# A change to a kernel

A Trainium2 kernel in Tile. Each change is traced through the code before it is run; then its result is given, and at the end why.

## The inputs

From the reference program:

~~~python
D_MODEL = 1024
BATCH = 1
SEQ = 1024
DEPTH = 1
HEAD_DIM = 64
A_HEADS = 8
B_HEADS = 8
IDX_HEADS = 8
IDX_DIM = 64
DILATED_PATTERNS = ((128, 1), (512, 4), (2048, 16))
TOPK_MAX = 256
D_A = A_HEADS * HEAD_DIM
D_B = B_HEADS * HEAD_DIM
D_FF = ((8 * D_MODEL + 767) // 768) * 256
ROPE_THETA = 10000.0
RMS_EPS = 1e-6
BLOCK = 128
ATTN_SCALE = HEAD_DIM ** -0.5
IDX_SCALE = (IDX_DIM ** -0.5) * (IDX_HEADS ** -0.5)
IN_SPLITS = (D_A, D_A, D_A, D_B, HEAD_DIM, HEAD_DIM, IDX_HEADS * IDX_DIM, IDX_DIM, IDX_HEADS, D_MODEL, D_MODEL)
IN_OFFSETS = tuple(int(o) for o in np.cumsum(IN_SPLITS)[:-1])
D_IN = int(sum(IN_SPLITS))
MLA_HEADS = 4
MLA_NOPE = 128
MLA_ROPE = 64
MLA_V = 128
Q_LORA = D_MODEL // 4
KV_LORA = D_MODEL // 8
MLA_QK = MLA_NOPE + MLA_ROPE
MLA_WIDTH = MLA_HEADS * MLA_V
DIFF_HEADS = 4
DIFF_D = 64
DIFF_V = 2 * DIFF_D
DIFF_QK_WIDTH = DIFF_HEADS * 2 * DIFF_D
DIFF_WIDTH = DIFF_HEADS * DIFF_V
MIX_WIDTH = MLA_WIDTH + DIFF_WIDTH
D_FF_2 = 4 * D_MODEL
def setup_inputs(seed=0):
    out = dict(first_inputs(seed))
    for name, value in second_inputs(seed + 1).items():
        if name != "x":
            out[name + "_2"] = value
    return out
def setup_inputs(seed=0):
    import zlib
    import numpy as np
    out = dict(_drawn_inputs(seed))
    spreads = {}
    factors = {'norm_mix': 4.861,
     'norm_ffn': 2.951,
     'attn_norm_w_2': 2.816,
     'q_a_norm_w_2': 8.0,
     'kv_a_norm_w_2': 8.0,
     'mla_q_norm_w_2': 8.0,
     'mla_k_norm_w_2': 8.0,
     'diff_q_norm_w_2': 5.674,
     'diff_k_norm_w_2': 6.226,
     'diff_out_norm_w_2': 41.178,
     'mlp_norm_w_2': 9.195}
    for name, (base, spread) in spreads.items():
        noise = np.random.default_rng([zlib.crc32(name.encode()), seed]).standard_normal(out[name].shape)
        drawn = base * np.exp(spread * noise) if base else spread * noise
        out[name] = __import__('jax').numpy.asarray(drawn.astype(out[name].dtype))
    for name, factor in factors.items():
        out[name] = (out[name] * factor).astype(out[name].dtype)
    return out
~~~

## The kernel

This version passes the check below. Parts that the changes do not touch are left out, as marked.

~~~python
import math
from contextlib import ExitStack
import numpy as np
import concourse.bass as bass
import concourse.tile as tile
from concourse import mybir
from concourse.masks import make_identity
F32 = mybir.dt.float32
F32R = mybir.dt.float32r
BF16 = mybir.dt.bfloat16
I32 = mybir.dt.int32
AF = mybir.ActivationFunctionType
ALU = mybir.AluOpType
AX = mybir.AxisListType
P = 128
T = 1024
NT = T // P
D = 1024
KD = D // P
# ... lines 20 to 25 left out
IDX_SCALE = (64 ** -0.5) * (8 ** -0.5)
MLA_SCALE = 192 ** -0.5
LAM_INIT = 0.8 - 0.6 * math.exp(0.0)
FF_GROUPS = [(0, D_FF // P % 4)] + [(c, 4) for c in range(D_FF // P % 4, D_FF // P, 4)]
# ... lines 30 to 48 stand in the diff
SKIP = 76
NGB = 0
MS = lambda nc: nc.gpsimd
YD = lambda h, j: True
def _tiles(w, cols=None):
    if cols is not None:
# ... lines 55 to 57 left out
    per = max(1, KD // kc)
# ... lines 59 to 61 left out
def _down_tiles(w, groups):
    out = []
    for c0, n in groups:
        out.append(_tiles(w[c0 * P:(c0 + n) * P]))
    return np.ascontiguousarray(np.concatenate(out, axis=0))
# ... lines 67 to 80 left out
def _angles():
    f32 = np.float32
    inv = (10000.0 ** (-np.arange(32) / 32.0)).astype(f32)
    ang = (np.arange(T, dtype=f32)[:, None] * inv[None, :]).astype(np.float64)
    return np.cos(ang).T.astype(f32), np.sin(ang).T.astype(f32)
def _buckets():
    rel = np.arange(-1023, 1024)
    n = np.abs(rel)
    edge = np.array([8 * 2 ** (i / 2) for i in range(1, 8)])
    large = 8 + np.sum(n[:, None] >= np.ceil(edge - 1e-9)[None, :], axis=1)
    return np.where(rel > 0, 16, 0) + np.where(n < 8, n, np.minimum(large, 15))
def _constants():
    f32 = np.float32
    cos, sin = _angles()
    c = {}
# ... lines 96 to 102 stand in the diff
    mult = ((dist <= 128).astype(int) + ((dist % 4 == 0) & (dist <= 512))
            + ((dist % 16 == 0) & (dist <= 2048)))
# ... lines 105 to 112 stand in the diff
    c["sel4"] = sel4
    selk = np.zeros((P, 1), f32)
    selk[0::2] = 1.0
    c["selk"] = selk
    sel2 = np.zeros((P, 2), f32)
# ... lines 118 to 121 left out
def prepare(inp):
    a = {k: np.asarray(v) for k, v in inp.items()}
    o = dict(_constants())
    o["xT"] = np.ascontiguousarray(a["x"][0].T.reshape(KD, P, T))
    w = a["w_in"][0]
    pair = np.arange(32)
    kx = np.concatenate([np.stack([2048 + pair + 32 * z, 2688 + pair + 32 * z], 1).reshape(-1)
                         for z in range(2)])
    cols = np.concatenate([kx, _rope_cols(2176, 8), _rope_cols(0, 8), _rope_cols(512, 8),
                           _rope_cols(1536, 8), np.arange(2760, 4808)])
    o["w_in"] = _tiles(w, cols)
    o["w_vw"] = np.ascontiguousarray(
        np.concatenate([w[:, 2112:2176], w[:, 2752:2760]], 1).reshape(KD, P, 72).transpose(1, 0, 2)
        .reshape(P, KD * 72))
# ... lines 136 to 144 left out
    kr = np.concatenate([np.repeat(384 + 32 * z + pair, 2) for z in range(2)])
    inter = np.stack([np.arange(64), 64 + np.arange(64)], 1).reshape(-1)
    dqk = np.concatenate([448 + c * P + inter for c in range(8)])
    o["w2_in"] = _tiles(w, np.concatenate([np.arange(0, 384), kr, dqk]))
    o["w2_dv"] = _v_tiles(w[:, 1472:1984])
    uq = a["w_uq_2"][0]
    nope = np.concatenate([h * 192 + np.arange(128) for h in range(4)])
    rope = _rope_cols(0, 4, width=192, off=128)
    o["w2_uq"] = _tiles(uq, nope)
    o["w2_uqr"] = np.ascontiguousarray(
        uq[:, rope].reshape(2, P, 2, P).transpose(1, 2, 0, 3).reshape(P, 512))
# ... lines 156 to 185 left out
class Core:
    def __init__(self, ctx, tc):
        self.tc, self.nc, self.ctx = tc, tc.nc, ctx
        self.const = ctx.enter_context(tc.tile_pool(name="const", bufs=1))
        self.wpool = ctx.enter_context(tc.tile_pool(name="wpool", bufs=2))
# ... lines 191 to 201 left out
    def load_const(self, src, shape, name, dtype=F32):
# ... lines 203 to 217 left out
    def load_w(self, src, n=T, eng=None, raw=None, pool=None, tag=None):
        nc = self.nc
        if pool is None:
            raw = self.wpool.tile([P, T], F32, name="w_raw", tag="wr")[:, :n]
            hi = self.wpool.tile([P, T], F32R, name="w_hi", tag="wh")[:, :n]
            lo = self.wpool.tile([P, T], F32R, name="w_lo", tag="wl")[:, :n]
        else:
            raw = raw[:, :n]
# ... lines 226 to 231 left out
    def split(self, hi, lo, src, scale=None, eng=None):
        nc = self.nc
        if scale is None:
            nc.scalar.activation(hi, src, AF.Copy)
            (eng or nc.vector).tensor_sub(lo, src, hi.bitcast(F32))
        else:
            nc.scalar.activation(hi, src, AF.Copy, scale=scale)
            nc.vector.scalar_tensor_tensor(lo, src, scale, hi.bitcast(F32),
                                           op0=ALU.mult, op1=ALU.subtract)
    def gemm_steps(self, ps, terms, m=P, halves=(0, 1), start=True, stop=True):
        nc = self.nc
        last = len(terms) - 1
# ... lines 244 to 253 left out
    def gemm(self, ps, terms, m=P, halves=(0, 1)):
        for _ in self.gemm_steps(ps, terms, m, halves):
# ... lines 256 to 259 left out
        ps = self.g()
        for _ in self.chunk_steps(ps, src, xs):
            pass
        return ps
    def chunk_steps(self, ps, src, xs):
        hi, lo = self.load_w(src) if isinstance(src, bass.AP) else src
        return self.gemm_steps(ps, [(hi[:, k * P:(k + 1) * P], lo[:, k * P:(k + 1) * P], *xs[k])
                                    for k in range(KD)])
    def v_weights(self, src, blk):
        return [self.load_w(src[blk * 2 + kh]) for kh in range(2)]
    def v_steps(self, ws, blk, xs, after):
        nc = self.nc
        for half in range(2):
            ps = self.g()
            for i in range(4):
                o = ps[:, i * 256:(i + 1) * 256]
                tk = slice((half * 4 + i) * P, (half * 4 + i + 1) * P)
                for k in range(KD):
                    hi, lo = ws[k // 4]
                    c = slice((k % 4) * 256, (k % 4 + 1) * 256)
# ... lines 280 to 284 left out
                    nc.tensor.matmul(o, xh[:, tk], lo[:, c], start=False, stop=(k == KD - 1))
                    yield
            after(blk, half, ps)
    def rsqrt_cols(self, out, src, scale=None):
        nc = self.nc
        n = src.shape[-1]
        v = self.small.tile([P, n], F32, name="rs_v", tag="rs_v")
        a = self.small.tile([P, n], F32, name="rs_a", tag="rs_a")
        if scale is None:
            v = src
        else:
            nc.vector.tensor_scalar(v, src, scale, EPS, op0=ALU.mult, op1=ALU.add)
# ... lines 297 to 302 left out
    def col_sums(self, terms, m=1, tag="t"):
        ps = self.bank(tag)
        for t in range(terms[0][0].shape[-1] // P):
            for i, (sq, sel) in enumerate(terms):
                self.nc.tensor.matmul(ps[:, t * m:(t + 1) * m], sq[:, t * P:(t + 1) * P],
# ... lines 308 to 314 stand in the diff
        for i, sq in enumerate(sqs):
# ... lines 316 to 326 stand in the diff
        n = terms[0][0].shape[-1] // P
        for t in range(n):
            for i, (b, sel) in enumerate(terms):
                for j in range(3):
# ... lines 331 to 333 left out
    def spread(self, cols, m=P, tag="o", halves=(0, 1)):
        for n in halves:
# ... lines 336 to 338 left out
            yield slice(n * 512, n * 512 + 512), ps[:m]
    def norm_rows(self, acc, rbc, scale, name):
# ... lines 341 to 343 left out
        for s, ps in self.spread(lambda t: rn[:, t:t + 1].to_broadcast([P, P])):
            nc.scalar.activation(rbc[:, s], ps, AF.Copy)
        return rn
    def rope(self, a, b, ca, cb, sa, sb, pool, tag, m=P, out=()):
        nc = self.nc
        t = list(out)
        for i, (x, f) in enumerate(((a, ca), (a, sa), (b, sb), (b, cb))):
            if len(t) <= i:
                t.append(pool.tile([P, T], F32, name=f"rope{i}", tag=tag))
            nc.vector.tensor_mul(t[i][:m], x, f)
# ... lines 354 to 359 stand in the diff
            hi = pool.tile([P, T], F32R, name="sp_hi", tag=tag)
            lo = pool.tile([P, T], F32R, name="sp_lo", tag=tag)
            self.split(hi[:m], lo[:m], o[:m], scale=scale[i], eng=eng)
            nc.sync.dma_start(scr[i * m:(i + 1) * m, :], hi[:m].bitcast(F32))
            nc.sync.dma_start(scr[(2 + i) * m:(3 + i) * m, :], lo[:m].bitcast(F32))
    def load(self, view, pool, tag, bufs=None, n=T):
# ... lines 366 to 368 left out
    def load_twice(self, view, pool, tag, bufs=None):
# ... lines 370 to 373 left out
    def scores(self, s, w, t, terms):
        nc = self.nc
        for n0 in range(0, w, 512):
            n1 = min(n0 + 512, w)
            for i, (q, k) in enumerate(terms):
# ... lines 379 to 386 left out
    def transposed(self, tiles, kb, pool):
        nc = self.nc
        ps = self.bank("t")
# ... lines 390 to 396 left out
        self.split(hi, lo, ps)
        return hi, lo
    def weighted(self, oc, tiles, nkb, vh, vl, pool):
        nc = self.nc
        for g in range(nkb // 2):
            hi, lo = self.transposed(tiles, 2 * g, pool)
            for b in range(2):
                c = slice(b * 256, b * 256 + 256)
# ... lines 405 to 425 left out
    def stream(self, items, later, pieces, per=6, early=1, every=12, first=0):
        n = pos = 0
        for i, (make, done, _) in enumerate(items):
# ... lines 429 to 440 left out
        for _ in pieces:
            later.tick()
        later.finish()
    def pipeline(self, jobs, ahead=6, lag=2, pre=5, rest=0):
# ... lines 445 to 458 left out
        for i, job in enumerate(jobs):
            for n, group in enumerate(job["groups"]):
# ... lines 461 to 463 left out
                last = n == len(job["groups"]) - 1
                waiting.append([group()] + ([job["done"]] if last else []))
# ... lines 466 to 474 left out
        for _ in range(rest):
            later.tick()
        return later
    def causal_jobs(self, load, mask, y, row0, den, pool, after=None):
        nc = self.nc
        state = {}
        def scores(j, t):
            def emit():
                if "ops" not in state:
                    state["ops"] = load()
                q, khh, kll, _ = state["ops"]
# ... lines 486 to 505 left out
        def group(j, g):
            def emit():
                v = state["ops"][3]
                hi, lo = self.transposed([state[2 * j], state[2 * j + 1]], 2 * g, pool)
                def products():
                    if j % 2 == 0 and g == 0:
                        state["o"] = self.bank("o")
                    oc = state["o"][:, (j % 2) * 256:(j % 2) * 256 + 256]
# ... lines 514 to 521 left out
        def done(j):
# ... lines 523 to 542 left out
    def finish_pair(self, y, den, hi, lo, pool):
# ... lines 544 to 550 left out
        for s, ps in self.spread(lambda t: ex[:, t].rearrange("p a b -> p (a b)"), tag="t"):
            nc.vector.tensor_mul(yn[:, s], y[:, s], ps)
            yield YS
        self.split(hi, lo, yn, eng=nc.gpsimd)
    def topk_steps(self, sc, tri, masks, pool):
# ... lines 556 to 566 left out
        def count(op):
            for i, t in reversed(list(enumerate(ts))):
# ... lines 569 to 571 left out
                if t >= 5:
                    nc.vector.tensor_scalar(junk[:, :w], sc[t], lim, None, op0=op)
                    nc.scalar.activation(junk[:, :w], junk[:, :w], AF.Copy, accum_out=cnt[:, i:i + 1])
# ... lines 575 to 587 left out
        for i, t in enumerate(ts):
# ... lines 589 to 593 left out
            nc.vector.tensor_tensor_scan(run[:, :w], self.one.to_broadcast([P, w]), eq[:, :w], 0.0,
                                         op0=ALU.mult, op1=ALU.add)
            nc.vector.scalar_tensor_tensor(run[:, :w], run[:, :w], need[:, i:i + 1], eq[:, :w],
                                           op0=ALU.is_le, op1=ALU.mult)
            nc.vector.scalar_tensor_tensor(eq[:, :w], sc[t], lim, run[:, :w],
# ... lines 599 to 605 stand in the diff
            per = KD // n
            for q in range(n):
                hi, lo = self.load_w(src[base + q])
                for j in range(per):
                    oc = q * per + j
                    ps = self.g()
# ... lines 612 to 619 stand in the diff
    dump = dump or (lambda name, ap: None)
    nc = tc.nc
    with ExitStack() as top:
        K = Core(top, tc)
        first_w = K.load_w(I["w_in"][0], eng=nc.vector)
        vecs = K.load_const(I["vecs"], I["vecs"].shape, "vecs")
# ... lines 626 to 636 left out
        def pool(stack, name, bufs=1, side="left"):
            return stack.enter_context(tc.tile_pool(name=name, bufs=bufs, side=side))
        scr = {n: [dscr([512, T], f"{n}{g}") for g in range(2)] for n in ("qi", "qa", "ka", "qb")}
        scr_kx = dscr([256, T], "kx")
        scr_v = dscr([8, P, NT * P], "va")
        scr_ga = dscr([KD, P, T], "ga")
        scr_gb = dscr([KD, P, T], "gb")
# ... lines 644 to 647 left out
        def kxhead(i):
            return scr_kx.rearrange("(r h) t -> h r t", h=2)[i]
# ... lines 650 to 653 left out
        with ExitStack() as ph:
# ... lines 655 to 658 left out
            xs, raw = [], []
            for k in range(KD):
                raw.append(wk.tile([P, T], F32, name=f"x{k}", tag="tr"[k % 2]))
                nc.sync.dma_start(raw[k], I["xT"][k])
            w_vw = K.load_w(I["w_vw"], KD * 72)
            for k in range(KD):
                h = up.tile([P, T], F32R, name=f"uh{k}")
                l = up.tile([P, T], F32R, name=f"ul{k}")
# ... lines 667 to 675 stand in the diff
            s2 = wk.tile([P, T], F32, name="s2", tag="r")
            tri = ep.tile([P, P], F32, name="tri")
            nc.sync.dma_start(tri, I["tri"])
            cr = up.tile([P, T], F32, name="cr")
            sr = up.tile([P, T], F32, name="sr")
            for t, n in ((c2, "cos2"), (s2, "sin2"), (cr, "cos"), (sr, "sin")):
                nc.sync.dma_start(t, I[n])
            win = I["w_in"]
            kraw = wk.tile([P, T], F32, name="kraw", tag="t")
            nc.scalar.activation(kraw, K.chunk(first_w, xs), AF.Copy)
            hi, lo = w_vw
            ps = K.g()
            K.gemm(ps, [(hi[:, k * 72:(k + 1) * 72], lo[:, k * 72:(k + 1) * 72], *xs[k])
                        for k in range(KD)], m=72)
            vw = wk.tile([P, T], F32, name="vw", tag="t")
            nc.scalar.activation(vw[:72], ps[:72], AF.Copy)
            rbc = up.tile([P, T], F32, name="rbc")
            rn = K.norm_rows(acc, rbc, 1.0 / D, "rn1")
            for t, eng in ((c2, nc.vector), (s2, nc.vector), (cr, nc.gpsimd), (sr, nc.gpsimd)):
                eng.tensor_mul(t, t, rbc)
            def pair_steps(c, sname, g):
                a, b = K.g(), K.g()
                yield from K.chunk_steps(a, win[c], xs)
                yield from K.chunk_steps(b, win[c + 1], xs)
                o1, o2 = K.rope(a, b, cr, cr, sr, sr, wk, "r")
                K.spill_parts(scr[sname][g], o1, o2, wk, "t", eng=None if sname == "qi" else nc.gpsimd)
# ... lines 702 to 710 stand in the diff
            wi = ep.tile([P, NT, 8], F32, name="wi")
            for t4 in range(2):
                pt = K.bank("t")
                for i in range(4):
# ... lines 715 to 718 left out
                ts4 = slice(t4 * 4, t4 * 4 + 4)
                K.split(vb[:, ts4, :64], vb[:, ts4, 64:], pv[:, :, :64])
# ... lines 721 to 724 left out
            def idx_pieces(heads):
                count = 0
                for h in heads:
                    q = K.load(head("qi", h), wk, "qis", bufs=2)
                    for t in sorted(sc):
                        for n0 in range(0, P * (t + 1), 512):
# ... lines 731 to 733 left out
                            for i, k in enumerate((kihh, kill)):
# ... lines 735 to 745 left out
            def weave(steps, pieces, every, skip=0):
                for i, _ in enumerate(steps):
                    if i >= skip and i % every == 0:
                        next(pieces, None)
            def value_half(blk, half, ps):
                vst = wk.tile([P, 4, 4, P], F32R, name="vst", tag="vst", bufs=2)
                for i in range(4):
                    t = half * 4 + i
                    src = ps[:, i * 256:(i + 1) * 256].rearrange("p (h d) -> p h d", d=64)
                    K.split(vst[:, :, i, :64], vst[:, :, i, 64:], src, scale=rn[:, t:t + 1])
# ... lines 756 to 808 left out
        K.banks(s=3, t=3, o=2)
# ... lines 810 to 815 left out
        with ExitStack() as ph:
# ... lines 817 to 820 left out
            nc.sync.dma_start(am, I["amask"])
# ... lines 822 to 850 left out
        K.banks(g=2, t=2, o=2)
# ... lines 852 to 854 left out
        with ExitStack() as ph:
            wk = pool(ph, "wk2", 2)
            lams = wk.tile([P, 4, 64], F32, name="lams", bufs=1)
            nc.sync.dma_start(lams.rearrange("p a b -> p (a b)"), I["lams"].to_broadcast([P, 256]))
            lp = wk.tile([P, 2, 64], F32, name="lp", bufs=1)
            ls = wk.tile([P, 2], F32, name="ls", bufs=1)
            nc.vector.tensor_mul(lp, lams[:, 0::2], lams[:, 1::2])
            nc.vector.tensor_reduce(ls, lp, axis=AX.X, op=ALU.add)
# ... lines 863 to 884 stand in the diff
                                      bt[:, :n])
            for c2 in range(KD // 2):
                wa = K.load_w(I["w_up_a"][c2])
                wb = K.load_w(I["w_up_b"][c2])
                for j in range(2):
                    c = 2 * c2 + j
# ... lines 891 to 904 left out
                    K.split(h, l, m)
# ... lines 906 to 911 left out
        xp = pool(x1s, "x1", side="right")
        x1 = [xp.tile([P, T], F32, name=f"x1_{c}") for c in range(KD)]
        def normed_input(ph, c, gcol, acc, wk):
            h = up.tile([P, T], F32R, name=f"uh{c}")
            l = up.tile([P, T], F32R, name=f"ul{c}")
            K.split(h, l, x1[c], scale=gcol)
            if c == 0:
                nc.scalar.activation(acc, x1[c], AF.Square)
            else:
                sq = wk.tile([P, T], F32, name="sq", tag="sq", bufs=1)
                nc.scalar.activation(sq, x1[c], AF.Square)
# ... lines 923 to 943 left out
        with ExitStack() as ph:
# ... lines 945 to 968 left out
                sq = acc1 if c == 0 else wk.tile([P, T], F32, name="sq", tag="a")
# ... lines 970 to 977 left out
            s1, s2 = K.col_sums([(acc1, None)]), K.col_sums([(acc2, None)], tag="o")
# ... lines 979 to 1014 left out
        with ExitStack() as ph:
# ... lines 1016 to 1019 left out
            wide = lambda a, w: a.unsqueeze(2).to_broadcast([P, NT, w])
# ... lines 1021 to 1035 left out
            def spill_two(dst, h, l):
                nc.sync.dma_start(dst[0], h.bitcast(F32))
                nc.sync.dma_start(dst[1], l.bitcast(F32))
            def two_parts(dst, src, scale=None):
                h = wk.tile([P, T], F32R, name="tph", tag="t")
                l = wk.tile([P, T], F32R, name="tpl", tag="t")
                K.split(h, l, src, scale=scale)
                spill_two(dst, h, l)
            win = I["w2_in"]
            def chunk_item(c, done):
                st = {}
                def fetch():
                    st["w"] = K.load_w(win[c])
                def make():
                    st["ps"] = K.g()
                    return K.chunk_steps(st["ps"], st["w"], xs)
                return make, lambda: done(st["ps"]), fetch
            S = {}
            cq = []
            def latent_q(c):
                def done(ps):
                    h = lp.tile([P, T], F32R, name="cqh", tag="cq", bufs=4)
                    l = lp.tile([P, T], F32R, name="cql", tag="cq", bufs=4)
                    K.split(h, l, ps, scale=vec["q_a_norm_w_2"][:, c:c + 1])
                    cq.append((h, l))
                    sq = squared(ps)
                    yield YQ
                    sums = K.part_sums([(sq, K.one16)])
                    if c == 0:
                        S["sq"] = col("sq0")
                        nc.vector.tensor_copy(S["sq"], sums)
                    else:
                        nc.vector.tensor_add(S["sq"], S["sq"], sums)
                        S["rq"] = rest_cols("rq", S["sq"], rt, 1.0 / 256)
                return chunk_item(c, done)
            def latent_kv(ps):
                S["ck"] = tuple(lp.tile([P, T], F32R, name=f"ck{i}", tag="ck", bufs=2) for i in range(2))
                K.split(*S["ck"], ps, scale=vec["kv_a_norm_w_2"])
                sq = squared(ps)
                yield YQ
                S["rkv"] = rest_cols("rkv", K.part_sums([(sq, K.one16)]), rt, 1.0 / 128)
            skr, fk, sqh = col("skr"), col("fk", 4), col("sqh", 4)
            def rope_k(ps):
                sq = squared(ps)
                c2 = wk.tile([P, T], F32, name="c2", tag="t")
                s2 = wk.tile([P, T], F32, name="s2", tag="t")
# ... lines 1082 to 1093 stand in the diff
                for key, src, n in (("wk", I["w2_uk"], 512), ("wv", I["w2_uv"], 512),
                                    ("wq", I["w2_uq"][0], T)):
                    load_static(key, src, n, key)
            def key_pieces():
                for h in range(4):
                    hs = slice(h * P, (h + 1) * P)
                    t = wk.tile([P, T], F32, name="kn", tag="kn", bufs=KNB)
                    sq = new_parts()
                    for n in range(2):
                        s = slice(n * 512, n * 512 + 512)
                        ps = K.bank("o")
                        K.gemm(ps, [(S["wk"][0][:, hs], S["wk"][1][:, hs], *S["ck"])], halves=(n,))
                        nc.scalar.activation(t[:, s], ps, AF.Copy, scale=vec["gk"][:, 0:1])
                        K.square_parts(sq, ps, wk, halves=(n,))
                        yield
                    later.add(key_rest(h, t, sq))
            def key_rest(h, t, sq):
                yield YK
                rkv, k4 = S["rkv"], by_head(fk, 4)
# ... lines 1113 to 1119 stand in the diff
                yield YK2
                for s, bc in K.spread(lambda i: f[:, i:i + 1].to_broadcast([P, P]), tag="t"):
                    nc.vector.tensor_mul(t[:, s], t[:, s], bc)
# ... lines 1123 to 1127 left out
                nc.vector.tensor_copy(ex, k4[:, :, 2 * i:2 * i + 2].unsqueeze(2).to_broadcast([P, NT, 64, 2]))
                yield 3
                ks = wk.tile([P, T], F32, name="kro", tag="kn", bufs=KNB)
                for s, bc in K.spread(lambda t: ex[:, t].rearrange("p a b -> p (a b)"), tag="t"):
                    nc.vector.scalar_tensor_tensor(ks[:, s], S["kr"][:, s], vec["gkr"], bc,
                                                   op0=ALU.mult, op1=ALU.mult)
                two_parts(scr_kr[i].rearrange("(l p) t -> l p t", l=2), ks)
            def value_pieces():
                for t in range(NT):
                    ps = K.bank("o")
                    tk = slice(t * P, (t + 1) * P)
                    ckh, ckl = S["ck"]
                    whv, wlv = S["wv"]
# ... lines 1141 to 1144 left out
                    K.split(vst[:, :, 0], vst[:, :, 1], ps.rearrange("p (h d) -> p h d", d=P),
                            scale=S["rkv"][:, t:t + 1])
# ... lines 1147 to 1149 left out
            def query_pieces():
                wh, wl = S["wq"]
                load_static("wr", I["w2_uqr"], 512, "wk")
                for h in range(4):
                    hi, lo = (wk.tile([P, T], F32R, name="qn", tag="qn", bufs=2) for _ in range(2))
                    sq = new_parts()
                    for n in range(2):
                        s = slice(n * 512, n * 512 + 512)
                        ps = K.bank("o")
                        K.gemm(ps, [(wh[:, (2 * h + k) * P:(2 * h + k + 1) * P],
                                     wl[:, (2 * h + k) * P:(2 * h + k + 1) * P], *cq[k])
                                    for k in range(2)], halves=(n,))
                        K.split(hi[:, s], lo[:, s], ps, scale=vec["gq"][:, 0:1])
                        K.square_parts(sq, ps, wk, halves=(n,))
# ... lines 1164 to 1169 left out
            def rope_pieces():
# ... lines 1171 to 1173 left out
                for n in range(2):
                    s = slice(n * 512, n * 512 + 512)
                    cs = lp.tile([P, T], F32, name="qcs", tag="krt")
                    cos, sin = cs[:, :512], cs[:, 512:]
# ... lines 1178 to 1180 left out
                    o1, o2 = (o[:, s] for o in qr)
                    for z, dst in ((0, (o1, o2)), (1, (t1[:, :512], t1[:, 512:]))):
                        ps = K.bank("o")
                        K.gemm(ps, [(wh[:, (2 * z + k) * P:(2 * z + k + 1) * P],
                                     wl[:, (2 * z + k) * P:(2 * z + k + 1) * P], *cq[k])
                                    for k in range(2)], halves=(n,))
                        K.square_parts(sqz[z], ps, wk, halves=(n,))
                        for d, f in zip(dst, (cos, sin) if z == 0 else (sin, cos)):
                            nc.vector.tensor_mul(d, ps, f)
                        yield
                    nc.gpsimd.tensor_sub(o1, o1, t1[:, :512])
                    nc.gpsimd.tensor_add(o2, o2, t1[:, 512:])
                K.spill_parts(scr_qr, *qr, wk, "t", scale=(vec["gq"][:, 1:2], vec["gq"][:, 2:3]))
                later.add(rope_rest(sqz))
            def rope_rest(sqz):
                yield YQ
                nc.vector.tensor_add(sqh, sqh, K.part_sums([(q, vec["sel4"]) for q in sqz], 4))
                f = rest_cols("fqr", sqh, S["rq"], 1.0 / 192, width=4)
                nc.vector.tensor_scalar(fq.rearrange("p t h -> p (t h)"), f, MLA_SCALE, None, op0=ALU.mult)
            def diff_item(i, h):
                dst, gn = ((scr_dq, "gdq"), (scr_dk, "gdk"))[i]
                def done(ps):
                    raw = wk.tile([P, T], F32, name="draw", tag="kn", bufs=KNB)
                    nc.scalar.activation(raw, ps, AF.Copy, scale=vec[gn])
                    sq = squared(ps)
                    yield YD1
                    f = rest_cols("fd", K.part_sums([(sq, vec["sel2"])], 2), rt, 1.0 / 64, width=2)
                    for n in range(2):
                        ex = wk.tile([P, 4, 64, 2], F32, name="ex", tag="ex", bufs=EXB)
                        nc.vector.tensor_copy(ex, by_head(f, 2)[:, 4 * n:4 * n + 4].unsqueeze(2)
                                              .to_broadcast([P, 4, 64, 2]))
                        yield Y2 if n == 0 else Y3
                        for s, bc in K.spread(lambda t: ex[:, t % 4].rearrange("p a b -> p (a b)"), tag="t",
                                              halves=(n,)):
                            nc.vector.tensor_mul(raw[:, s], raw[:, s], bc)
                    two_parts(dst[h].rearrange("(l p) t -> l p t", l=2), raw)
                return chunk_item(4 + 4 * i + h, done)
            def diff_values(blk, half, ps):
                for i in range(4):
                    t = half * 4 + i
                    vst = wk.tile([P, 2, 2, P], F32R, name="vsd", tag="t")
                    K.split(vst[:, :, 0], vst[:, :, 1],
                            ps[:, i * 256:(i + 1) * 256].rearrange("p (h d) -> p h d", d=P),
# ... lines 1224 to 1230 stand in the diff
                    yield from f()
            def diff_values_item(blk):
                st = {}
                def fetch():
                    st["w"] = K.v_weights(I["w2_dv"], blk)
# ... lines 1236 to 1238 left out
            items += [diff_values_item(blk) for blk in range(2)]
            big = items[1][2]
            items[1] = (*items[1][:2], lambda: (big(), static()))
            with K.manual_pe():
                K.stream(items, later, pieces(), early=SE, every=SV, first=SF)
# ... lines 1244 to 1248 left out
        op = pool(os_, "o2", side="right")
        parts = [(op.tile([P, T], F32R, name=f"oh{c}"), op.tile([P, T], F32R, name=f"ol{c}"))
                 for c in range(KD)]
        with ExitStack() as ph:
# ... lines 1253 to 1262 left out
            def values(src):
                v = st.tile([P, NT, 2, P], F32R, name="v", tag="dv")
                nc.sync.dma_start(v.rearrange("p t l d -> p (t l d)").bitcast(F32),
                                  src.rearrange("p t c -> p (t c)"))
                return v[:, :, 0], v[:, :, 1]
            def groups(state, j, first, finish):
                def group(g):
                    def emit():
                        hi, lo = K.transposed([state[2 * j], state[2 * j + 1]], 2 * g, pp)
                        def products():
                            if j % 2 == 0 and g == 0:
                                state["o"] = K.bank("o")
                            oc = state["o"][:, (j % 2) * 256:(j % 2) * 256 + 256]
# ... lines 1276 to 1285 left out
            def mla_jobs(h):
# ... lines 1287 to 1307 left out
                def done(j):
# ... lines 1309 to 1323 left out
            def diff_jobs(h):
# ... lines 1325 to 1340 left out
                            state["sq"] = K.small.tile([P, NT], F32, name="dsq", tag="dsq")
# ... lines 1342 to 1357 left out
                def done(j):
                    def emit():
# ... lines 1360 to 1369 left out
                        nc.vector.tensor_copy(state["sq"][:, t0:t0 + 4], K.col_sums([(osq, None)]))
# ... lines 1371 to 1374 left out
                        nc.vector.tensor_mul(dv, state["sq"], di)
# ... lines 1376 to 1379 left out
                        for n in range(2):
                            yield YF if n == 0 else 3
                            for s, bc in K.spread(lambda t: fo[:, t:t + 1].to_broadcast([P, P]), tag="t",
                                                  halves=(n,)):
# ... lines 1384 to 1408 left out
        x1 = [xp.tile([P, T], F32, name=f"x3_{c}") for c in range(KD)]
        up = pool(us, "u4")
        rb = up.tile([P, T], F32, name="rb")
        with ExitStack() as ph:
# ... lines 1413 to 1415 left out
            weights = {c: K.load_w(I["w2_out"][c]) for c in range(2)}
            def residual(c):
                nc.sync.dma_start(x1[c], scr_x[c])
                nc.vector.scalar_tensor_tensor(x1[c], x1[c], vec["norm_final"][:, c:c + 1], r1b,
                                               op0=ALU.mult, op1=ALU.mult)
            def added(c, ps):
                nc.vector.tensor_add(x1[c], x1[c], ps)
# ... lines 1423 to 1426 left out
            with K.manual_pe():
                for s, ps in K.spread(lambda t: r12[:, t:t + 1].to_broadcast([P, P])):
                    nc.scalar.activation(r1b[:, s], ps, AF.Copy)
                first = [K.g() for _ in range(2)]
                n = 0
                for c in range(2):
                    residual(c)
                    for _ in K.gemm_steps(first[c], terms(c, range(KD - 1)), stop=False):
# ... lines 1435 to 1438 left out
                for c in range(2):
                    for _ in K.gemm_steps(first[c], terms(c, (KD - 1,)), start=False):
                        pass
                    added(c, first[c])
            for c in range(2, KD):
                residual(c)
                added(c, K.chunk(I["w2_out"][c], parts))
            K.norm_rows(acc, rb, 1.0 / D, "rn4")
            dump("x3_3", x1[3])
        os_.close()
        with ExitStack() as ph:
            hp = pool(ph, "act2", 6)
            wk = pool(ph, "wk8", 3)
            def relu2(c):
                ps = K.chunk(I["w2_up"][c], xs)
# ... lines 1454 to 1456 left out
                l = hp.tile([P, T], F32R, name="al", tag="al")
                nc.scalar.activation(h, a, AF.Square)
                nc.scalar.activation(a, a, AF.Square)
# ... lines 1460 to 1466 stand in the diff
        "w_in_2 q_a_norm_w_2 w_uq_2 kv_a_norm_w_2 w_ukv_2 mla_q_norm_w_2 mla_k_norm_w_2 "
        "diff_q_norm_w_2 diff_k_norm_w_2 lambda_q1_2 lambda_k1_2 lambda_q2_2 lambda_k2_2 "
        "diff_out_norm_w_2 w_out_2 mlp_norm_w_2 w_up_2 w_down_2 rel_bias_2").split()
def kernel(**inputs):
# ... lines 1471 to 1474 left out
    for name, a in prepare({n: inputs[n] for n in _INS}).items():
# ... lines 1476 to 1479 left out
    out = nc.dram_tensor("out_0_dram", (KD, P, T), F32, kind="ExternalOutput").ap()
# ... lines 1481 to 1485 left out
~~~

## The check

Each version is built for the chip and then run in the instruction-level simulator with its race detector on. The run must end, and the outputs must be finite and agree with the reference within bounds. A version can fail by a data race, a semaphore race, a deadlock, NaN or inf, wrong values, a read of memory that it has not written, or a refusal by the build. The simulator fills memory that was never written with NaN and refuses most reads of bytes that still belong to an earlier tile. Tile gives a tile its slot at its first write; tiles of one tag take their slots in the order in which the code first writes them, while other ready work may be reordered; a deadlock over slots is found when the kernel is built.

## Change 1, to the kernel above

~~~diff
--- before.py
+++ after.py
@@ -30,19 +30,19 @@
 FF2_GROUPS = [(g * 4, 4) for g in range(D_FF2 // P // 4)]
 FIRST_IDX_TILE = 2
 YS = 4
-YQ = 8
-YD1 = 8
+YQ = 9
+NSQ = 3
+YD1 = 9
 TWO = ()
 YO, YF, YM = 2, 5, 2
 RST = 2
-KNB, YK, YK2 = 5, 8, 4
-Y2, Y3 = 6, 1
+KNB, YK, YK2 = 5, 7, 6
+Y2, Y3 = 6, 2
 SQB = 2
-PE3 = lambda nc: (nc.vector, nc.vector, nc.vector)
 SBB = 3
 EXB = 1
 STG, AH2, LG2 = 3, 6, 2
-SE, SV, SF = 1, 12, 4
+SE, SV, SF = 1, 16, 2
 VECS = (("norm_mix", 8), ("norm_ffn", 8), ("norm_final", 8), ("attn_norm_w_2", 8), ("mlp_norm_w_2", 8),
         ("q_a_norm_w_2", 2), ("kv_a_norm_w_2", 1), ("diff_out_norm_w_2", 1), ("gq", 3), ("gk", 3),
         ("gkr", 1), ("gdq", 1), ("gdk", 1), ("sel4", 4), ("selk", 1), ("sel2", 2))
@@ -96,7 +96,7 @@
     c["cos"] = np.repeat(cos, 4, axis=0)
     c["sin"] = np.repeat(sin, 4, axis=0)
     c["cos2"] = np.tile(np.repeat(cos, 2, axis=0), (2, 1))
-    c["sin2"] = np.tile(np.repeat(sin, 2, axis=0), (2, 1))
+    c["sin2"] = np.concatenate([np.repeat(sin, 2, axis=0), np.repeat(-sin, 2, axis=0)])
     p = np.arange(P)[:, None]
     col = np.arange(T)[None, :]
     dist = p + 896 - col
@@ -105,8 +105,9 @@
     mult = np.where(dist >= 0, mult, 0)
     c["amask"] = np.where(mult > 0, 8.0 * np.log(np.maximum(mult, 1)), NEG).astype(f32)
     c["tri"] = np.where(np.arange(P)[None, :] <= p, 0.0, NEG).astype(f32)
-    onehot = np.zeros((32, 2048), f32)
-    onehot[_buckets(), np.arange(2047)] = 1.0
+    onehot = np.zeros((64, 2048), f32)
+    for i in range(2):
+        onehot[_buckets() + 32 * i, np.arange(2047)] = 1.0
     c["onehot"] = onehot
     sel4 = np.zeros((P, 4), f32)
     sel4[np.arange(P), np.arange(P) % 4] = 1.0
@@ -308,7 +309,7 @@
                                       self.one if sel is None else sel,
                                       start=(i == 0), stop=(i == len(terms) - 1))
         return ps[:, :terms[0][0].shape[-1] // P * m]
-    def square_parts(self, b, src, pool, halves=(0, 1)):
+    def square_parts(self, b, src, pool, halves=(0, 1), eng=None):
         nc = self.nc
         sqs = [pool.tile([P, 512], F32, name="sq", tag="sq", bufs=SQB) for _ in halves]
         cols = [slice(n * 512, n * 512 + 512) for n in halves]
@@ -316,11 +317,11 @@
             nc.scalar.activation(sq, src[:, i * 512:(i + 1) * 512], AF.Square)
         for s, sq in zip(cols, sqs):
             nc.scalar.activation(b[:, 0, s], sq, AF.Copy)
-        e = PE3(nc)
+        eng = eng or nc.vector
         for s, sq in zip(cols, sqs):
-            e[0].tensor_sub(sq, sq, b[:, 0, s])
-            e[1].tensor_copy(b[:, 1, s], sq)
-            e[2].tensor_sub(b[:, 2, s], sq, b[:, 1, s])
+            eng.tensor_sub(sq, sq, b[:, 0, s])
+            eng.tensor_copy(b[:, 1, s], sq)
+            eng.tensor_sub(b[:, 2, s], sq, b[:, 1, s])
         return b
     def part_sums(self, terms, m=1, tag="t"):
         ps = self.bank(tag)
@@ -354,6 +355,12 @@
         nc.gpsimd.tensor_sub(t[0][:m], t[0][:m], t[2][:m])
         nc.gpsimd.tensor_add(t[1][:m], t[1][:m], t[3][:m])
         return t[0], t[1]
+    def rope_rows(self, dst, src, cos, sin, tmp):
+        nc = self.nc
+        nc.vector.tensor_mul(dst, src, cos)
+        nc.vector.tensor_mul(tmp[64:], src[:64], sin[:64])
+        nc.vector.tensor_mul(tmp[:64], src[64:], sin[64:])
+        nc.gpsimd.tensor_add(dst, dst, tmp)
     def spill_parts(self, scr, o1, o2, pool, tag, m=P, scale=(None, None), eng=None):
         nc = self.nc
         for i, o in enumerate((o1, o2)):
@@ -599,7 +606,7 @@
                                            op0=ALU.is_gt, op1=ALU.add)
             nc.vector.tensor_scalar(masks[t], eq[:, :w], -1.0, -NEG, op0=ALU.add, op1=ALU.mult)
             yield
-    def add_down(self, src, groups, x_res, act_fn, done=None):
+    def add_down(self, src, groups, x_res, act_fn, done=None, tail=None):
         base = 0
         for gi, (c0, n) in enumerate(groups):
             acts = [act_fn(c0 + i) for i in range(n)]
@@ -612,8 +619,15 @@
                     self.gemm(ps, [(hi[:, (j * n + i) * P:(j * n + i + 1) * P],
                                     lo[:, (j * n + i) * P:(j * n + i + 1) * P], *acts[i])
                                    for i in range(n)])
+                    last = gi == len(groups) - 1
+                    if last and oc == KD - 1 and tail is not None:
+                        for i in range(2):
+                            s = slice(i * 512, i * 512 + 512)
+                            self.nc.vector.tensor_add(x_res[oc][:, s], x_res[oc][:, s], ps[:, s])
+                            tail(oc, s)
+                        continue
                     self.nc.vector.tensor_add(x_res[oc], x_res[oc], ps)
-                    if done is not None and gi == len(groups) - 1:
+                    if done is not None and last:
                         done(oc)
             base += n
 def build(tc, I, out, dump=None, stop=99):
@@ -667,9 +681,12 @@
                 K.split(h, l, raw[k], scale=vec["norm_mix"][:, k:k + 1])
                 xs.append((h, l))
             for k in range(KD):
-                nc.scalar.activation(raw[k], raw[k], AF.Square)
+                if k < NSQ:
+                    nc.gpsimd.tensor_mul(raw[k], raw[k], raw[k])
+                else:
+                    nc.scalar.activation(raw[k], raw[k], AF.Square)
                 if k >= 2:
-                    (nc.vector if k % 2 == 0 else nc.gpsimd).tensor_add(raw[k % 2], raw[k % 2], raw[k])
+                    nc.vector.tensor_add(raw[k % 2], raw[k % 2], raw[k])
             acc = raw[0]
             nc.vector.tensor_add(acc, acc, raw[1])
             c2 = wk.tile([P, T], F32, name="c2", tag="r")
@@ -702,9 +719,12 @@
             def pair(c, sname, g):
                 for _ in pair_steps(c, sname, g):
                     pass
-            rot = [wk.tile([P, T], F32, name="kro", tag="qis", bufs=2) for _ in range(2)]
-            o1, o2 = K.rope(kraw[:64], kraw[64:], c2[:64], c2[64:], s2[:64], s2[64:], wk, "t", m=64, out=rot)
-            K.spill_parts(scr_kx, o1, o2, wk, "r", m=64)
+            rot, tmp = (wk.tile([P, T], F32, name=n, tag="qis", bufs=2) for n in ("kro", "krt"))
+            K.rope_rows(rot, kraw, c2, s2, tmp)
+            khi, klo = (wk.tile([P, T], F32R, name=n, tag="r") for n in ("kxh", "kxl"))
+            K.split(khi, klo, rot)
+            for i, t in enumerate((khi, klo)):
+                nc.sync.dma_start(scr_kx[i * P:(i + 1) * P], t.bitcast(F32))
             kihh = K.load_twice(kxhead(1)[:64], ep, "kihh")
             kill = K.load_twice(kxhead(1)[64:], ep, "kill")
             nc.vector.tensor_mul(vw[:72], vw[:72], rbc[:72])
@@ -863,22 +883,23 @@
             nc.scalar.activation(ls, ls, AF.Exp)
             nc.vector.tensor_sub(nlam, ls[:, 1:2], ls[:, 0:1])
             nc.vector.tensor_scalar(nlam, nlam, LAM_INIT, None, op0=ALU.subtract)
-            tb = wk.tile([32, 4], F32, name="tb", bufs=1)
-            nc.sync.dma_start(tb, I["rel_bias"])
+            tb = wk.tile([64, 4], F32, name="tb", bufs=1)
+            for i in range(2):
+                nc.sync.dma_start(tb[i * 32:i * 32 + 32], I["rel_bias"])
             nc.vector.tensor_scalar(tb, tb, 8.0, None, op0=ALU.mult)
-            tbh = wk.tile([32, 4, P], F32R, name="tbh", bufs=1)
-            tbl = wk.tile([32, 4, P], F32R, name="tbl", bufs=1)
-            K.split(tbh, tbl, tb.unsqueeze(2).to_broadcast([32, 4, P]))
+            tbs = wk.tile([64, 4, P], F32R, name="tbs", bufs=1)
+            wide = tb.unsqueeze(2).to_broadcast([64, 4, P])
+            nc.scalar.activation(tbs, wide, AF.Copy)
+            nc.vector.tensor_sub(tbs[32:], wide[32:], tbs[32:].bitcast(F32))
             for i in range(4):
-                oh = wk.tile([32, 512], F32, name="oh", tag="oh", bufs=2)
-                ohr = wk.tile([32, 512], F32R, name="ohr", tag="ohr", bufs=2)
+                oh = wk.tile([64, 512], F32, name="oh", tag="oh", bufs=2)
+                ohr = wk.tile([64, 512], F32R, name="ohr", tag="ohr", bufs=2)
                 nc.sync.dma_start(oh, I["onehot"][:, i * 512:(i + 1) * 512])
                 nc.scalar.activation(ohr, oh, AF.Copy)
                 n = 512 - i // 3
                 for h in range(4):
                     ps = K.bank("o")
-                    nc.tensor.matmul(ps, tbh[:, h], ohr, start=True, stop=False)
-                    nc.tensor.matmul(ps, tbl[:, h], ohr, start=False, stop=True)
+                    nc.tensor.matmul(ps, tbs[:, h], ohr, start=True, stop=True)
                     bt = wk.tile([P, 512], F32, name="bt", tag="bt", bufs=2)
                     nc.scalar.activation(bt, ps, AF.Copy)
                     nc.sync.dma_start(scr_g[h].rearrange("a (p c) -> (a p) c", p=P)[:, i * 512:i * 512 + n],
@@ -1082,12 +1103,11 @@
                 nc.sync.dma_start(c2, I["cos2"])
                 nc.sync.dma_start(s2, I["sin2"])
                 kr = S["kr"] = lp.tile([P, T], F32, name="krt", tag="krt")
-                rot = [kr, wk.tile([P, T], F32, name="kr2", tag="t")]
-                K.rope(ps[:64], ps[64:], c2[:64], c2[64:], s2[:64], s2[64:], wk, "t", m=64, out=rot)
-                nc.scalar.activation(kr[64:], rot[1][:64], AF.Copy)
+                K.rope_rows(kr, ps, c2, s2, wk.tile([P, T], F32, name="kr2", tag="t"))
                 yield YQ
                 nc.vector.tensor_mul(skr, K.part_sums([(sq, vec["selk"])]), rt)
                 nc.vector.tensor_mul(skr, skr, rt)
+                S["skr"] = skr
             def load_static(key, src, n, tag):
                 S[key] = K.load_w(src, n, raw=wk.tile([P, T], F32, name="raw", tag="t"), pool=lp, tag=tag)
             def static():
@@ -1113,7 +1133,7 @@
                 f, v = (wk.tile([P, NT], F32, name=n, tag=n, bufs=2) for n in ("kf", "kv"))
                 nc.vector.tensor_mul(v, K.part_sums([(sq, K.one16)]), rkv)
                 nc.vector.tensor_mul(v, v, rkv)
-                nc.vector.tensor_add(v, v, skr)
+                nc.vector.tensor_add(v, v, S["skr"])
                 K.rsqrt_cols(f, v, 1.0 / 192)
                 nc.vector.tensor_mul(k4[:, :, h], f, rt)
                 nc.vector.tensor_mul(f, f, rkv)
@@ -1224,7 +1244,7 @@
                             scale=rt[:, t:t + 1])
                     nc.sync.dma_start(scr_vd.rearrange("h p t c -> p h t c")[:, blk * 2:blk * 2 + 2, t],
                                       vst.rearrange("p h l d -> p h (l d)").bitcast(F32))
-            items = [latent_q(0), latent_q(1), chunk_item(2, latent_kv), chunk_item(3, rope_k)]
+            items = [chunk_item(3, rope_k), chunk_item(2, latent_kv), latent_q(0), latent_q(1)]
             items += [diff_item(i, h) for i in range(2) for h in range(4)]
             def pieces():
                 for f in (key_pieces, value_pieces, query_pieces, rope_pieces):
@@ -1460,7 +1480,8 @@
                 nc.vector.tensor_sub(l, a, h.bitcast(F32))
                 return h, l
             K.add_down(I["w2_down"], FF2_GROUPS, x1, relu2,
-                       done=lambda c: nc.sync.dma_start(out[c], x1[c]))
+                       done=lambda c: nc.sync.dma_start(out[c], x1[c]),
+                       tail=lambda c, s: nc.sync.dma_start(out[c][:, s], x1[c][:, s]))
         us.close()
         x1s.close()
 _INS = ("x norm_mix w_in w_up_a w_up_b w_out norm_ffn w_gate w_up w_down norm_final attn_norm_w_2 "
~~~

### Trace

1. Hunks in order.
   - Constants: YQ 9, NSQ 3, YD1 9, YK 7, YK2 6, Y3 2, SV 16, SF 2; PE3 is removed.
   - `sin2`: lower 64 rows negated. `onehot`: 64 rows.
   - `square_parts`: optional engine, vector by default.
   - New `rope_rows`.
   - `add_down`: `tail` handles the last output chunk in halves.
   - Input squares: three move to gpsimd; the adds go to vector.
   - Index key: tags `qis` and `r`, DRAM `scr_kx`.
   - Bias table: `tb`, `tbs`, `oh`, `ohr` on 64 partitions, one matmul instead of two, bank `o`.
   - `rope_k`: uses `rope_rows` and sets `S["skr"]`; `key_rest` reads it.
   - `items`: reordered.
   - Final `add_down`: gets `tail`.

2. Does the rotation keep its sign? `tmp[64:] = src[:64]*sin[:64]` is a·sin; `tmp[:64] = src[64:]*sin[64:]` is −b·sin. After `tensor_add(dst, dst, tmp)`, rows 0–63 hold a·cos − b·sin and rows 64–127 hold b·cos + a·sin. The old `rope` gave t0−t2 and t1+t3, the same pair. In the first phase `s2` is also multiplied by `rbc`, which keeps the sign. Both printed loads of `sin2` feed `rope_rows`.

3. Are the operands legal? In `tmp[64:]` both inputs start at partition 0; in `tmp[:64]` both start at 64. The Trainium skill's VectorE page warns about two SBUF inputs starting in different quadrants, and neither instruction has that. The output starts elsewhere, as the removed `b` products did when they wrote `t[i][:64]`. In `rope_k`, `src` is `ps` in PSUM, the only PSUM input. The gpsimd add sees only `kr` and `kr2`, both SBUF. All 128 rows of `tmp` are written before the add.

4. Is the `scr_kx` layout kept? The old spill with m=64 wrote hi(o1) at rows 0–63, hi(o2) at 64–127, lo(o1) at 128–191, lo(o2) at 192–255. Now `khi` goes to 0–127 and `klo` to 128–255, with `rot` = [o1; o2]. It is identical, so `kxhead` reads the same rows.

5. Could slots block there? `kro` and `krt` take the two `qis` slots that the two old `kro` tiles took. `khi` and `klo` are two `r` tiles where the old spill made four. `c2` and `s2`, also in `r`, are last read in `rope_rows`, before `khi`'s write, so there is no cycle. In `rope_k`, `t` tiles fall from c2, s2, kr2 plus two products to three in all.

6. Squares: k=0,1,2 use `nc.gpsimd.tensor_mul(raw[k], raw[k], raw[k])`, in SBUF; k=3..7 use ScalarE. k=2 adds into `raw[0]`, k=3 into `raw[1]`, k=7 into `raw[1]`. The earlier `K.split` reads the unsquared tile, and Tile tracks that WAR. `acc` is still the total.

7. Bias matmul. `tb` rows 0–31 and 32–63 both come from `rel_bias` by two DMAs, then are scaled by 8. The activation writes the rounded value to all 64 rows of `tbs`; `tensor_sub(tbs[32:], wide[32:], tbs[32:].bitcast(F32))` turns rows 32–63 into the remainder in place. Inputs and output all start at partition 32. `onehot` has ones at b and b+32, so the contraction over 64 rows gives hi[b]+lo[b], the two old matmuls summed. `start=True, stop=True` opens and closes the group. `oh` loads a [64,512] slice of the 64×2048 table, so shapes agree. Does `wide` clash with the later lambda `wide = lambda a, w`? That assignment comes in a later phase and rebinds the name before its uses.

8. `add_down`: the last group has gi=7, n=4, per=2, q=3, j=1, so oc=7. It adds columns 0–511, stores them, then 512–1023, then `continue`. The other oc=0..6 use `done`. Every `out[c]` is stored exactly once. The first block's call leaves `tail` None. Each half-store reads what the add just wrote.

9. Does the new item order define names before use? The order is now `rope_k`, `latent_kv`, `latent_q(0)`, `latent_q(1)`. `items[1]`'s fetch still adds `static()`, now beside `latent_kv`. With `first=SF` = 2, the first key piece reads `S["wk"]` and `S["ck"]` in item 2. `S["ck"]` is assigned before `latent_kv`'s first `yield`, and that item is number 1. The body of `stream` and of `later` is left out, so the exact moment cannot be shown.

10. `S["skr"]`, a new dictionary key: a missing one would stop the build. Taking 48 matmul steps per chunk and 6 per tick gives 8 ticks per item. With ticks counted from the end of item 1, `rope_k` ended at −8 and resumes 9 ticks later, at 1. `latent_kv` resumes at 9 and sets `S["rkv"]`. The first `key_rest` is added at the third piece, about step 48 (tick 8), and runs after YK=7, at 15. Both keys exist by then. `value_pieces` begins at the ninth piece, tick 24, after `rkv`. `query_pieces` begins at the 17th piece, about tick 45, and `cq` is full at tick 16.

11. Could the longer delays close a slot cycle under `manual_pe`? `kn` has five slots. h0 lives ticks 2–21, h1 8–26, h2 13–31, h3 18–37; the first `draw` comes at 24. At most about four are live where the heads overlap, fewer than when pieces began with the diff items. Parts tiles: at tick 16–17 about four are live (q0, q1, h1, h2), close to the earlier four or five. A waiting fourth is freed by q0's sums at 17, before the next `o` bank reuse near 18. The slot count of `new_parts` is left out; no cycle follows from the printed lines.

12. `square_parts` with `eng` None runs the same three vector operations. No other printed line uses `PE3`.

13. Weighing: no printed line yields a certain fault. The riskiest access is `S["skr"]` and `S["ck"]` under the earlier start `SF = 2`; placing `chunk_item(3, rope_k), chunk_item(2, latent_kv)` at the head of `items` closes it by the tick count. Next is slot pressure under the new delays. The forecast is a pass, with the remaining risk in a build refusal or a slot deadlock.

Verdict before the run: it passes the check (chance of passing: 83 in 100).

### Result

The version passed the check.

## Why change 1 passed

A near version read memory that it had not written, or went out of bounds:

~~~text
RuntimeError: Attempt to read data for sbuf tensor skr_13161 (id: 1800) accessed memory that's potentially conflicting with
  - ah_12456 (line 977, 
~~~

From that version to this one:

~~~diff
--- before.py
+++ after.py
@@ -33,9 +33,9 @@
 YQ = 9
 NSQ = 3
-YD1 = 7
+YD1 = 9
 TWO = ()
 YO, YF, YM = 2, 5, 2
 RST = 2
-KNB, YK, YK2 = 5, 6, 6
+KNB, YK, YK2 = 5, 7, 6
 Y2, Y3 = 6, 2
 SQB = 2
@@ -43,5 +43,5 @@
 EXB = 1
 STG, AH2, LG2 = 3, 6, 2
-SE, SV, SF = 1, 14, 3
+SE, SV, SF = 1, 16, 2
 VECS = (("norm_mix", 8), ("norm_ffn", 8), ("norm_final", 8), ("attn_norm_w_2", 8), ("mlp_norm_w_2", 8),
         ("q_a_norm_w_2", 2), ("kv_a_norm_w_2", 1), ("diff_out_norm_w_2", 1), ("gq", 3), ("gk", 3),
@@ -1108,4 +1108,5 @@
                 nc.vector.tensor_mul(skr, K.part_sums([(sq, vec["selk"])]), rt)
                 nc.vector.tensor_mul(skr, skr, rt)
+                S["skr"] = skr
             def load_static(key, src, n, tag):
                 S[key] = K.load_w(src, n, raw=wk.tile([P, T], F32, name="raw", tag="t"), pool=lp, tag=tag)
@@ -1133,5 +1134,5 @@
                 nc.vector.tensor_mul(v, K.part_sums([(sq, K.one16)]), rkv)
                 nc.vector.tensor_mul(v, v, rkv)
-                nc.vector.tensor_add(v, v, skr)
+                nc.vector.tensor_add(v, v, S["skr"])
                 K.rsqrt_cols(f, v, 1.0 / 192)
                 nc.vector.tensor_mul(k4[:, :, h], f, rt)
@@ -1244,5 +1245,5 @@
                     nc.sync.dma_start(scr_vd.rearrange("h p t c -> p h t c")[:, blk * 2:blk * 2 + 2, t],
                                       vst.rearrange("p h l d -> p h (l d)").bitcast(F32))
-            items = [latent_q(0), latent_q(1), chunk_item(2, latent_kv), chunk_item(3, rope_k)]
+            items = [chunk_item(3, rope_k), chunk_item(2, latent_kv), latent_q(0), latent_q(1)]
             items += [diff_item(i, h) for i in range(2) for h in range(4)]
             def pieces():
~~~

The place most easily broken is `key_rest`, which adds the column `rope_k` leaves in `skr`. Tile orders accesses by the order the code writes them, so an add written ahead of the product has nothing to wait for and reads whatever the slot holds. That rule comes from the code and the message.

In the near version `rope_k` was the fourth item while pieces began at `SF` 3. Under the count of 48 steps per chunk and 6 per tick (the loop in `stream` is left out), its sums come about tick 17 from the end of `latent_kv`. The first `key_rest` is added near step 38, tick 6, and with `YK` 6 reads `skr` near tick 12. The message agrees: `skr` is read over bytes conflicting with `ah`, an older tile.

Now `items` opens with `chunk_item(3, rope_k), chunk_item(2, latent_kv)`. The write lands about tick 1 and the read about tick 15. `YK` 7 alone would not suffice. `S["skr"] = skr` also turns a wrong order into a missing key at build; that is not run.

The kernel before the change used `SF` 4, `YQ` 8, `YK` 8 and `SV` 12: write near tick 8, read near 14.

On a chip. No chip run of this version is shown, and a pass in the simulator leaves that open.

The trace in hindsight. The forecast was right. Step 10 decided it: it put the `rope_k` resume at tick 1 and the first `key_rest` at tick 15, and named a missing `S["skr"]` as the danger. Steps 9 to 11 rest on the left-out body of `stream` and of `later`; step 11 also guesses the earlier parts count and leaves out the `kro` tiles of tag `kn`. Step 8's "first block's call leaves `tail` None" concerns a left-out call. The result settles the slot-cycle doubt of step 11 and the key-order doubt of steps 9 and 10 for the checker.

To carry over. When delays, start points or item order of interleaved generators change, count for each shared tile whether its writer is emitted before its first reader; Tile cannot make a read wait for a write that comes later in the code.
